# A change to a kernel

A Trainium2 kernel in raw Bass. Each change is traced through the code before it is run; then its result is given, and at the end why.

## The inputs

From the reference program:

~~~python
D_MODEL = 1024
BATCH = 1
SEQ = 256
DEPTH = 2
ATT_HEADS = 8
ATT_QK_DIM = 64
ATT_V_DIM = 2 * ATT_QK_DIM
ATT_QK_WIDTH = ATT_HEADS * 2 * ATT_QK_DIM
ATT_WIDTH = ATT_HEADS * ATT_V_DIM
ROPE_THETA = 10000.0
Q_BLOCK = 128
CONV_WIDTH = 1024
CONV_KERNEL = 31
DN_HEADS = 8
DN_HEAD_DIM = 128
DN_WIDTH = DN_HEADS * DN_HEAD_DIM
DN_SHORT_CONV = 4
DN_CHUNK = 64
N_BRANCHES = 3
RMS_EPS = 1e-6
LN_EPS = 1e-5
IN_WIDTHS = (ATT_QK_WIDTH, ATT_QK_WIDTH, ATT_WIDTH, ATT_WIDTH,
             2 * CONV_WIDTH, CONV_WIDTH,
             DN_WIDTH, DN_WIDTH, DN_WIDTH, DN_WIDTH, DN_HEADS, DN_HEADS,
             N_BRANCHES * D_MODEL)
IN_DIM = sum(IN_WIDTHS)
_first_inputs = first_inputs
_narrow_inputs = first_inputs
CTX_LEN = 256
GRID_W = 64
N_HEADS = 8
N_KV_HEADS = 2
KV_GROUP = N_HEADS // N_KV_HEADS
HEAD_DIM = 128
ATTN_WIDTH = N_HEADS * HEAD_DIM
KV_WIDTH = N_KV_HEADS * HEAD_DIM
ROPE_AXIS_DIM = HEAD_DIM // 2
HYENA_WIDTH = D_MODEL // 2
HYENA_PROJ = 3 * HYENA_WIDTH
def setup_inputs(seed=0):
    out = dict(first_inputs(seed))
    for name, value in second_inputs(seed + 1).items():
        if name != "x":
            out[name + "_2"] = value
    return out
def setup_inputs(seed=0):
    import zlib
    import numpy as np
    out = dict(_drawn_inputs(seed))
    spreads = {}
    factors = {'ctx_2': 5.777,
     'b_mod_2': 5.959,
     'norm_mix_2': 3.162,
     'q_norm_2': 8.0,
     'k_norm_2': 8.0,
     'conv_b_2': 8.0,
     'filt_b1_2': 3.381,
     'filt_b2_2': 4.342,
     'filt_freq_2': 6.013,
     'norm_ffn_2': 2.822}
    for name, (base, spread) in spreads.items():
        noise = np.random.default_rng([zlib.crc32(name.encode()), seed]).standard_normal(out[name].shape)
        drawn = base * np.exp(spread * noise) if base else spread * noise
        out[name] = jnp.asarray(drawn.astype(out[name].dtype))
    for name, factor in factors.items():
        out[name] = (out[name] * factor).astype(out[name].dtype)
    return out
~~~

## The kernel

This version passes the check below. Parts that the changes do not touch are left out, as marked.

~~~python
import math
import numpy as np
import concourse.bass as bass
from concourse import mybir
from contextlib import ExitStack
P = 128
D = 1024
KD = D // P
T = 256
NT = T // P
DEPTH = 2
HEADS = 8
QK_DIM = 64
CONV_K = 31
SHORT_K = 4
# ... lines 16 to 20 left out
N_MOD = 6
# ... lines 22 to 24 left out
TILES = 16
RING = 4
# ... lines 27 to 29 left out
MOD_COLS = 32
MOD_TILES = P // MOD_COLS
# ... lines 32 to 34 left out
def constants():
# ... lines 36 to 41 left out
    c["until"] = (i[:, None] <= i[None, :]) * 1.0
    c["later"] = np.where(i[:, None] <= i[None, :], 0.0, NEG)
    causal = np.where(i[:, None] >= i[None, :], 0.0, NEG)
    c["causal1"] = np.concatenate([np.zeros((P, P)), causal], 1)
    lv = []
    for s in (1, 2, 4, 8, 16, 32, 64):
        lv.append(((i[:, None] // (2 * s) == i[None, :] // (2 * s))
                   & (i[:, None] % (2 * s) < s) & (i[None, :] % (2 * s) >= s)) * 1.0)
    c["levels"] = np.concatenate(lv, 1)
    rot1 = np.zeros((P, P))
    for d in range(P):
        if d % QK_DIM < QK_DIM // 2:
            rot1[d + QK_DIM // 2, d] = -1.0
        else:
            rot1[d - QK_DIM // 2, d] = 1.0
    c["rot1"] = rot1
    c["tab1"] = np.zeros((P, 2 * T))
    rot2 = np.zeros((P, P))
    for d in range(0, P, 2):
        rot2[d + 1, d] = -1.0
        rot2[d, d + 1] = 1.0
    c["rot2"] = rot2
    t = np.arange(T)
    half = P // 2
    inv2 = (10000.0 ** (-np.arange(0, half, 2, dtype=f) / half)).astype(np.float32)
    ang = np.concatenate([(t // 64)[:, None].astype(np.float32) * inv2,
                          (t % 64)[:, None].astype(np.float32) * inv2], 1).astype(f)
    c["cos2"] = np.repeat(np.cos(ang).T, 2, 0)
    c["sin2"] = np.repeat(np.sin(ang).T, 2, 0)
    inv1 = 10000.0 ** (-np.arange(0, QK_DIM, 2, dtype=f) / QK_DIM)
    c["inv1"] = np.tile(inv1, 4)[:, None]
    tt = np.linspace(0.0, 1.0, T)[:, None]
    w = (TWO_PI / T) * np.arange(T)[:, None]
    fr = np.linspace(1e-4, 15, 16)[None, :]
    z = np.concatenate([tt, np.cos(fr * w), -np.sin(fr * w)], 1)
    c["zT"] = np.concatenate([z.T, np.zeros((P - 33, T))], 0)
    deltas = np.abs(np.linspace(math.log(1e-2) / 1.5, math.log(1e-2) / 0.3, HY))
    dec = np.exp(-tt * deltas)
# ... lines 80 to 85 left out
    c["dft_fwd"] = rows(np.concatenate([re, im_n], 1))
# ... lines 87 to 89 left out
    c["dft_bwd"] = rows(np.concatenate([bre, bim], 1))
    ire, iim = 2.0 * np.cos(ph.T) / N_FFT, -2.0 * np.sin(ph.T) / N_FFT
    ire[0] *= 0.5
    iim[0] = np.cos(math.pi * t) / N_FFT
    c["idft"] = rows(np.concatenate([ire, iim], 0))
    for name, v in (("eps6", 1e-6), ("eps5", 1e-5), ("half_pi", math.pi / 2)):
        c[name] = np.full((P, 1), v)
    for name, v in (("lam_init", [0.8 - 0.6 * math.exp(-0.3 * l) for l in range(DEPTH)]),):
        c[name] = np.tile(np.array(v)[None], (P, 1))
    return c
CONST_W = {"until": P, "later": P, "causal1": T, "levels": 7 * P, "rot1": P, "tab1": 2 * T,
           "ident": P, "ones": P, "eps6": 1, "eps5": 1, "half_pi": 1, "lam_init": DEPTH, "inv1": 1, "sel": 2,
           "rot2": P, "cos2": T, "sin2": T, "zT": T, "dft_fwd": NT * N_FFT, "idft": 4 * T,
           "decay": NT * HY, "dft_bwd": NT * N_FFT}
EARLY = ("ident", "rot2")
PARAM_W = {"norm_w": DEPTH * KD, "attn_subln_w": DEPTH, "conv_dw_w": DEPTH * KD * CONV_K,
           "conv_dw_b": DEPTH * KD, "conv_ln_w": DEPTH * KD, "conv_ln_b": DEPTH * KD,
           "dn_conv_w": DEPTH * 24 * SHORT_K, "dn_a_log": DEPTH * HEADS, "dn_dt_bias": DEPTH * HEADS,
           "dn_norm_w": DEPTH, "final_norm_w": KD, "lam_qk": DEPTH * 4 * QK_DIM, "w_ba": DEPTH * KD * 16,
# ... lines 109 to 118 left out
CONST_AT, N_CONST = starts(CONST_W)
N_KEPT = CONST_AT["decay"]
# ... lines 121 to 140 left out
MOD_PARTS = [(0, 3), (3, 5), (5, 6)]
# ... lines 142 to 160 left out
    both = []
    for row, turn, out in zip(spread(rows, len(outs)), spread([None] + turns[:-1], len(outs)), outs):
        both += turn + row + [out]
    both = [x for x in both if x] + turns[-1:]
# ... lines 165 to 202 left out
        add = lambda name, a, b: out.extend((name, l, i) for i in range(a, b))
# ... lines 204 to 221 left out
        add = lambda name, a, b: out.extend((name, l, i) for i in range(a, b))
# ... lines 223 to 235 left out
        for half in range(FF_PARTS[l]):
# ... lines 237 to 246 left out
DRAINED, count = {}, 0
for x in ORDER:
    count += x[0] not in ("dn", "hy2") and x not in LAST_ADDS
    DRAINED[x] = count
TAKEN = [x for x in ORDER if x not in LAST_ADDS
         and (x[0] in ("ag", "c_out", "az", "a_out", "w_out", "oa", "oh", "w_out2", "down")
              or (x[0] in ("gu", "d_out") and x[2] % 2) or (x[0] == "cz" and x[2] >= EARLY_CZ))]
TAKE = {x: q for q, x in enumerate(TAKEN)}
# ... lines 255 to 270 left out
def piece_table():
# ... lines 272 to 289 left out
    for t, m, place, reader, at, own in pieces:
        before = (t // TILES - RING + 1) * TILES
# ... lines 292 to 316 left out
def build(nc, w_stream, params, fw4, pos, xT, ctxT, consts, out):
# ... lines 318 to 325 left out
    with ctx:
# ... lines 327 to 331 left out
        def sem(name):
            if name not in made:
                made[name] = ctx.enter_context(nc.semaphore(name))
            return made[name]
# ... lines 336 to 343 left out
        WB_HI = sb("wb_hi", PARAM_W["w_ba"], dt=F32R)
        WB_LO = prm_r[:, PARAM_AT["w_ba"]:PARAM_AT["w_ba"] + PARAM_W["w_ba"]]
# ... lines 346 to 348 left out
        HL = typed("HL", START["H"], KD, 2 * T)
        HH = sb("HH", KD, 2 * T, dt=F32R)
        rstd = sb("rstd", 2 * T)
        take = sb("take", 4, 2 * T)
        hn = sb("hn", 2048)
        at_buf = sb("at_buf", 3072)
        sq = at_buf[:, 1024:3072]
        big = sb("big", 15616)
# ... lines 357 to 376 left out
        pg = ctx.enter_context(nc.psum_tensor("pg", [P, 4, 512], F32))
        ps = ctx.enter_context(nc.psum_tensor("ps", [P, 4, 512], F32))
        ps_flat = ps[:, :, :].rearrange("p a b -> p (a b)")
        def C(name, at=0, n=None):
            a = CONST_AT[name] + at
            return cst[:, a:a + (n or CONST_W[name])]
        DECAY, DFT_BWD = hn[:, 0:NT * HY], hn[:, NT * HY:NT * (HY + N_FFT)]
        def PR(name, at=0, n=1):
            a = PARAM_AT[name] + at
            return prm[:, a:a + n]
        sc = PR("lam_qk", 0, KD * MOD_COLS).rearrange("p (a b) -> p a b", a=KD)
        ident, ones, eps6, eps5 = C("ident"), C("ones"), C("eps6"), C("eps5")
        tab = C("tab1").rearrange("p (a b) -> p a b", a=2)
# ... lines 390 to 393 left out
            return ap.unsqueeze(2).broadcast_to([P, ap.shape[1], n])
        QK = cut(big, 0, 16, T)
        V = cut(big, 4096, NT, D)
        U = cut(big, 6144, KD, CONV_K - 1 + T)
        DN = cut(big, 8432, 24, T)
        CV = X[:, :, T:2 * T]
        MG = H[:, :, T:2 * T]
        AT_S = cut(at_buf, 0, 2, 2 * T)
        AT_A = cut(at_buf, 1024, 2, 2 * T)
        AT_T = cut(at_buf, 2048, 2, 2 * T)
        CVH, CVL = HH[:, :, T:2 * T], XL[:, :, T:2 * T]
        AOH, AOL = HH[:, :, T:2 * T], cut(big_r, 0, 16, T)
        MGH, MGL = HH[:, :, T:2 * T], HL[:, :, T:2 * T]
# ... lines 407 to 410 left out
        DT0, LT0, IN0, LM0, LM1, TT0, TM, XS = (cut(big, 2048 + j * PAIRS, PAIRS) for j in range(8))
        DT1, LT1, IN1 = (cut(at_buf, 1536 + j * PAIRS, PAIRS) for j in range(3))
        VB, UG, VN = (cut(big, 6144 + j * PAIRS, PAIRS) for j in (0, 1, 3))
        LM = [LM0, LM1]
        DGATE = cut(big, 4096, KD, T)
        KBG, KDEC, NW, S1, QG0, EXR0 = (cut(at_buf, j * 2 * P, 2, P) for j in range(6))
        TT1, QG1, EXR1 = cut(hn, 0, PAIRS), cut(hn, PAIRS, 2, P), cut(hn, PAIRS + 2 * P, 2, P)
# ... lines 418 to 421 left out
        BA_ROWS, BA_T = ps[0:16, 3, 0:T], rstd[0:16, 0:T]
# ... lines 423 to 453 left out
        YFT = sq.rearrange("p (a b) -> p a b", a=4)
# ... lines 455 to 460 left out
        NORM_USER = {1: ("ag", 1, 0), 3: ("k2", 0, 0), 4: ("gu", 0, 0), 5: ("k2", 1, 0), 6: ("gu", 1, 0)}
# ... lines 462 to 465 left out
        ROPE2 = [16, 21]
        IT2 = [[(h, s, b) for h in range(HEADS) for s in range(n) for b in range(NT)] for n in N_SEQ]
        IT2_BASE = [0, len(IT2[0])]
        HIGH_AT = [[NT * n * (h + 1) + LAG + 1 for h in range(HEADS - 1)] for n in N_SEQ]
# ... lines 470 to 475 stand in the diff
        DK_FIRST = 22
        LAST_SILU = 16
        MGQ = H[:, :, T:2 * T]
# ... lines 479 to 485 left out
        def x_done(i, m=KD - 2):
            name, l = {1: ("w_out", 0), 2: ("w_out", 1), 4: ("w_out2", 0), 5: ("down", 0), 6: ("w_out2", 1), 7: ("down", 1)}[i]
            return TAKE[name, l, m + (KD * (FF_PARTS[l] - 1) if name == "down" else 0)] + 1
# ... lines 489 to 491 left out
        def _(sp):
# ... lines 493 to 499 left out
            first, after = slice(0, CONST_AT["tab1"]), slice(early.stop, N_KEPT)
            sp.dma_start(cst[:, first], consts[:, first]).then_inc(sem("tables"), 16)
            sp.dma_start(cst[:, after], consts[:, after]).then_inc(sem("tables"), 16)
# ... lines 503 to 510 left out
        def _(pool):
# ... lines 512 to 530 left out
            def drained(name, l, i):
                ahead(CHUNK[name, l, i])
                pool.wait_ge(sem("drained"), DRAINED[name, l, i])
            def zero_conv_pad():
                pool.memset(U[:, :, 0:CONV_K - 1], 0.0).then_inc(sem("conv_pad"), 1)
            def conv_gate(l):
                for m in range(KD):
                    a, g = taken("ag", l, 2 * m), taken("ag", l, 2 * m + 1)
                    drained("ag", l, 2 * m + 1)
                    pool.tensor_tensor(U[:, m, CONV_K - 1:], take[:, a, 0:T], take[:, g, 0:T], MUL)\
                        .then_inc(sem("take_used"), 2)
            def times_z(name, l, m, branch, high, low):
# ... lines 543 to 545 left out
                else:
                    drained(name, l, m)
# ... lines 548 to 550 left out
                pool.tensor_tensor(low[:, m, :], branch[:, m, :], high[:, m, :].bitcast(F32), SUB).then_inc(sem("take_used"), 1)
# ... lines 552 to 562 left out
            def merge(name, l, m, first):
                g, y = taken(name, l, 2 * m), taken(name, l, 2 * m + 1)
                drained(name, l, 2 * m + 1)
                if first:
                    pool.tensor_tensor(MG[:, m, :], take[:, g, 0:T], take[:, y, 0:T], MUL).then_inc(sem("take_used"), 2)
                else:
                    link(pool.tensor_tensor(take[:, y, 0:T], take[:, g, 0:T], take[:, y, 0:T], MUL))
                    pool.tensor_tensor(MG[:, m, :], MG[:, m, :], take[:, y, 0:T], ADD).then_inc(sem("take_used"), 2)
            def add_to_x(name, l, n, first=0):
                for m in range(KD):
                    if (name, l, first + m) in LAST_ADDS:
                        continue
                    drained(name, l, first + m)
                    pool.tensor_tensor(X[:, m, 0:n], X[:, m, 0:n], take[:, taken(name, l, first + m), 0:n], ADD)\
                        .then_inc(sem("take_used"), 1)
            for l in range(DEPTH):
                if l:
                    pool.wait_ge(sem("take_used"), x_done(l))
# ... lines 581 to 603 left out
                    pool.tensor_tensor(MG[:, m, :], MG[:, m, :], take[:, y, 0:T], ADD).then_inc(sem("take_used"), 1)
# ... lines 605 to 616 left out
                    pool.tensor_tensor(MG2[m][:, 0:n], take[:, g, 0:n], take[:, y, 0:n], MUL).then_inc(sem("take_used"), 2)
# ... lines 618 to 621 left out
                    pool.tensor_tensor(MG2[m][:, 0:n], MG2[m][:, 0:n], take[:, y, 0:n], ADD).then_inc(sem("take_used"), 2)
# ... lines 623 to 629 left out
                            .then_inc(sem("take_used"), 1)
                    add_to_x("down", l, n, KD * part)
        @block.scalar
        def _(act):
# ... lines 634 to 649 left out
            def drain(j, dst, func=ACT.Copy, n=T, scale=1.0):
                act.activation(dst, ready(j)[:, 0:n], func, scale=scale).then_inc(sem("drained"), 1)
            def to_take(name, l, i, func=ACT.Copy, n=T, scale=1.0):
                q = TAKE[name, l, i]
                ahead(CHUNK[name, l, i])
                if q >= 4:
                    act.wait_ge(sem("take_used"), q - 3)
                drain(CHUNK[name, l, i], take[:, q % 4, 0:n], func, n, scale)
            def by_tanh(l, i):
                q = TAKE["c_out", l, i]
                ahead(CHUNK["c_out", l, i])
                act.wait_ge(sem("take_used"), q - 3)
                act.activation(take[:, q % 4, 0:T], ready(CHUNK["c_out", l, i])[:, 0:T], ACT.Tanh, scale=0.5).then_inc(sem("half_tanh"), 1)
                act.wait_ge(sem("half_tanh"), KD * l + i // 2 + 1)
                act.activation(take[:, q % 4, 0:T], take[:, q % 4, 0:T], ACT.Copy, bias=0.5, scale=0.5).then_inc(sem("drained"), 1)
            def drain_fill(items):
                for name, l, i in items:
                    if name == "mod":
                        k = MODS * l + i
                        if k >= 2:
                            act.wait_ge(sem("drained"), DRAINED[MOD_TURNS[k - 2]])
                        act.activation(mod_rows[:, i % 2, :], ready(CHUNK[name, l, i]), ACT.Copy).then_inc(sem("drained"), 1)
# ... lines 672 to 701 left out
            def hyena_in(l, j):
                n, ns = N_TOK[l], N_SEQ[l]
                w = (l * 12 + j) * HY_TAPS
                act.activation((X0, X1, VX)[j // 4][:, j % 4, 0:n], ready(CHUNK["hy2", l, j])[:, 0:n], ACT.Identity,
                               bias=PR("conv_b", l * 12 + j), scale=PR("conv_w", w + 1)).then_inc(sem("hy_first"), 1)
# ... lines 707 to 709 left out
            def inverse_root(dst, sums, eps, scale, done):
                roots[0] += 1
                act.activation(dst, sums, ACT.Ln, bias=eps, scale=scale).then_inc(sem("log_root"), 1)
                act.wait_ge(sem("log_root"), roots[0])
                act.activation(dst, dst, ACT.Exp, scale=-0.5).then_inc(sem(done), 1)
            def norm_square(i, m):
# ... lines 716 to 721 left out
                elif i and m == KD - 1:
                    act.wait_ge(sem("x_last"), (1, 2, 4, 5, 6, 7).index(i) + 1)
                elif i:
                    act.wait_ge(sem("take_used"), x_done(i, m))
# ... lines 726 to 734 left out
            def updates(i, put):
                for m in range(KD + 2):
# ... lines 737 to 739 left out
                        ahead(CHUNK[LAST_OF[i]])
                    if m == KD + 1:
                        log_exp_tables()
# ... lines 743 to 748 stand in the diff
                for k in range(KD):
                    if k == KD // 2:
                        drain_fill(norm_mods(i, "after"))
                    act.wait_ge(sem("normed"), KD * (i - 3) + k + 1)
                    for s in range(n // T):
                        ins = act.activation(HH[:, k, s * T:(s + 1) * T], H[:, k, s * T:(s + 1) * T], ACT.Identity,
                                             bias=mod[:, l, 3 * which * KD + k, s:s + 1])
                    ins.then_inc(sem("h_high"), 1)
            def high_part(i, k):
                act.wait_ge(sem("h_whole"), KD * SPLIT_NORMS.index(i) + k + 1)
                act.activation(HH[:, k, 0:N_NORM[i]], H[:, k, 0:N_NORM[i]], ACT.Copy).then_inc(sem("h_high"), 1)
            def hn_square(src):
                a, b = src.shape[1], src.shape[2]
                act.activation(sq[:, 0:a * b].rearrange("p (a b) -> p a b", a=a), src, ACT.Square)\
                    .then_inc(sem("hn_sq"), 1)
            def hn_root(i, cols, scale, first=0):
# ... lines 765 to 776 left out
            def filter_spectrum(l, parts):
                for ft in parts:
                    act.wait_ge(sem("kf_ready"), 4 * l + ft + 1)
                    act.activation(KFT[:, ft, :], ps[:, KF_BANKS[ft % 2], :], ACT.Copy).then_inc(sem("kf_done"), 1)
            def attention_exp(l, it):
# ... lines 782 to 784 left out
                for m in range(2):
                    ins = act.activation(AT_S[:, i % 2, m * T:m * T + e], AT_S[:, i % 2, m * T:m * T + e], ACT.Exp,
                                         bias=at_m[:, i % 2, m:m + 1], accum_out=at_l[:, i % 2, m:m + 1])
                ins.then_inc(sem("att_exp"), 1)
            def attention_turned(l, it):
# ... lines 790 to 794 left out
                act.activation(AT_T[:, i % 2, 0:e], ps[:, 2, 0:e], ACT.Copy).then_inc(sem("att_turned"), 1)
            def delta_gates(l):
                act.wait_ge(sem("abs_a"), l + 1)
                act.activation(BETA, BA[:, :, 0:HEADS], ACT.Tanh, scale=0.5).then_inc(sem("beta"), 1)
                log_exp_tables()
                act.activation(B1, B1, ACT.Exp, scale=-1.0).then_inc(sem("exp_abs"), 1)
                act.wait_ge(sem("exp_abs"), l + 1)
                act.activation(B2, B1, ACT.Ln, bias=1.0).then_inc(sem("ln_abs"), 1)
                act.wait_ge(sem("ln_abs"), l + 1)
                act.activation(GC, B2, ACT.Exp, scale=-1.0).then_inc(sem("over_abs"), 1)
            def delta_decay(l):
                sums = ready(CHUNK["decay", l, 0])[:, 0:2 * HEADS].rearrange("p (c h) -> p c h", c=NT)
                act.activation(BEG, sums, ACT.Exp)
                act.activation(NGC, sums, ACT.Copy, scale=-1.0).then_inc(sem("drained"), 1)
            def delta_exps(l, u):
# ... lines 810 to 813 left out
                for p in range(4):
                    h, c = 2 * u + p // 2, p % 2
                    ins = act.activation(DT[:, p * P:(p + 1) * P], DT[:, p * P:(p + 1) * P], ACT.Exp,
                                         bias=NGC[:, c, h:h + 1])
                ins.then_inc(sem("d_exp"), 1)
                act.activation(EXRS[u % 2], sums[:, :, 1, :], ACT.Exp).then_inc(sem("d_exr"), 1)
            def delta_turned(l, u):
                act.wait_ge(sem("d_t0"), 4 * l + u + 1)
                act.activation(TM, ps[:, 0, :], ACT.Copy).then_inc(sem("d_tm"), 1)
            def delta(l, u):
# ... lines 824 to 827 left out
                for s in range(1, 7):
                    fill()
                    act.wait_ge(sem("d_x"), 6 * i + s)
                    act.activation(XS, ps[:, 1, :], ACT.Copy).then_inc(sem("d_xs"), 1)
# ... lines 832 to 837 left out
                for hh in range(2):
                    ins = act.activation(VN[:, hh * P:(hh + 1) * P], ps[:, 2, (2 + hh) * P:(3 + hh) * P], ACT.Copy,
                                         scale=BETA[:, 0, 2 * u + hh:2 * u + hh + 1])
# ... lines 841 to 843 left out
                act.activation(S1, ps[:, 3, 0:2 * P].rearrange("p (a b) -> p a b", a=2), ACT.Copy).then_inc(sem("d_s1"), 1)
                fill()
                act.wait_ge(sem("d_v1"), i + 1)
                for hh in range(2):
                    ins = act.activation(VN[:, (2 + hh) * P:(3 + hh) * P], ps[:, 1, hh * P:(hh + 1) * P], ACT.Copy,
                                         scale=BETA[:, 1, 2 * u + hh:2 * u + hh + 1])
# ... lines 850 to 854 left out
                act.activation(DN[:, 2 * u:2 * u + 2, :], ps[:, 3, :].rearrange("p (a b) -> p a b", a=2), ACT.Copy).then_inc(sem("d_out"), 1)
# ... lines 856 to 859 left out
            ahead(0, CHUNK["ag", 0, 1])
# ... lines 861 to 866 left out
            act.activation(WB_HI[:, :], PR("w_ba", 0, PARAM_W["w_ba"]), ACT.Copy).then_inc(sem("wb_high"), 1)
            for l in range(DEPTH):
                for m in range(KD):
                    to_take("ag", l, 2 * m)
# ... lines 871 to 876 stand in the diff
                        act.wait_ge(sem("ang"), 2)
                        act.activation(tab[:, 0, :], RR[:, 0, :], ACT.Sin).then_inc(sem("rope_table"), 1)
                    if l == 0 and m == 3:
                        act.wait_ge(sem("lam_dots"), 1)
                        act.activation(lam[:, 0:4], lam[:, 0:4], ACT.Exp).then_inc(sem("lam_exp"), 1)
                        act.activation(sc[:, :, 0:2], PR("c", 0, 2 * KD).rearrange("p (a b) -> p a b", a=KD), ACT.Silu)\
# ... lines 883 to 888 stand in the diff
                    act.wait_ge(sem("sconv"), 24 * l + j + 1)
                    act.activation(DN[:, j, :], DN[:, j, :], ACT.Silu).then_inc(sem("dn_silu"), 1)
                def half_root(norms, half):
                    hn_root(HN_BASE1(l) + norms[half], 1024, 1.0, 1024)
                for j in range(24):
                    if j in DQ_AT:
                        half_root(DQ_N, DQ_AT.index(j))
                    if j == LN_SQUARE:
                        act.wait_ge(sem("ln_centered"), l + 1)
                        act.activation(hn.rearrange("p (a b) -> p a b", a=KD), CV, ACT.Square).then_inc(sem("ln_sq"), 1)
                    act.activation(DN[:, j, :], ready(CHUNK["dn", l, j])[:, 0:T], ACT.Copy,
                                   scale=PR("dn_conv_w", (24 * l + j) * SHORT_K + SHORT_K - 1)).then_inc(sem("dn_first"), 1)
                    if j % 2 and 1 < j < LAST_SILU + 3:
                        dn_silu(j - 3)
                        dn_silu(j - 2)
                    if j == 12:
                        act.wait_ge(sem("dn_silu"), 24 * l + 8)
                        act.activation(MGQ, DN[:, 0:8, :], ACT.Square).then_inc(sem("hn_sq"), 2)
                    if j == 18:
                        act.wait_ge(sem("dn_silu"), 24 * l + 16)
                        act.activation(sq.rearrange("p (a b) -> p a b", a=8), DN[:, 8:16, :], ACT.Square).then_inc(sem("hn_sq"), 2)
# ... lines 910 to 914 left out
                act.activation(EXA, PR("dn_a_log", l * HEADS, HEADS), ACT.Exp).then_inc(sem("exp_a"), 1)
# ... lines 916 to 921 left out
                for m in range(KD):
                    if m == KD // 2:
                        drain_fill([("cz", l, 2)])
                    act.activation(CV[:, m, :], CV[:, m, :], ACT.Silu, bias=PR("conv_ln_b", l * KD + m),
                                   scale=PR("conv_ln_w", l * KD + m)).then_inc(sem("ln_silu"), 1)
# ... lines 927 to 952 left out
                for m in range(KD):
# ... lines 954 to 957 left out
                    act.activation(DNH[:, m, :], DN[:, m, :], ACT.Copy).then_inc(sem("dn_high"), 1)
# ... lines 959 to 963 left out
                if l == DEPTH - 1:
                    act.dma_start(hn[:, :], consts[:, N_KEPT:]).then_inc(sem("filter_tables"), 16)
                def merged_high(m):
                    act.wait_ge(sem("take_used"), TAKE["d_out", l, 2 * m + 1] + 1)
                    act.activation(MGH[:, m, :], MG[:, m, :], ACT.Copy).then_inc(sem("mg_high"), 1)
# ... lines 969 to 990 left out
            def attention2_exp(i, s):
                n = 2 * T if s == 0 else T
                act.wait_ge(sem("a2_max"), i + 1)
                act.activation(AT_S[:, i % 2, 0:n], ps[:, i % 2, 0:n], ACT.Exp, bias=at_m[:, i % 2, 0:1],
                               scale=P ** -0.5, accum_out=at_l[:, i % 2, 0:1]).then_inc(sem("a2_exp"), 1)
            def attention2_turned(i, s):
# ... lines 997 to 1000 left out
                act.activation(AT_T[:, i % 2, 0:n], ps[:, 2, 0:n], ACT.Copy).then_inc(sem("a2_turned"), 1)
            def attention2_high(l, h):
                act.wait_ge(sem("a2_out"), IT2_BASE[l] + NT * N_SEQ[l] * (h + 1))
                act.activation(A2H[l][h], Q2_[:, h, 0:N_TOK[l]], ACT.Copy).then_inc(sem("a2_high"), 1)
            def gated(name, l, i, m, which):
                q = TAKE[name, l, i]
                ahead(CHUNK[name, l, i])
                act.wait_ge(sem("take_used"), q - 3)
                src = ready(CHUNK[name, l, i])
                for s in range(N_SEQ[l]):
                    ins = act.activation(take[:, q % 4, s * T:(s + 1) * T], src[:, s * T:(s + 1) * T], ACT.Copy,
                                         scale=mod[:, l, which * KD + m, s:s + 1])
                ins.then_inc(sem("drained"), 1)
# ... lines 1014 to 1021 left out
                act.wait_ge(sem("drained"), DRAINED["k2", l, 1])
# ... lines 1023 to 1028 left out
                        act.wait_ge(sem("drained"), DRAINED["q2", l, j])
# ... lines 1030 to 1055 left out
                    act.wait_ge(sem("take_used"), TAKE["oh", l, 2 * m + 1] + 1)
# ... lines 1057 to 1075 left out
                    act.wait_ge(sem("take_used"), TAKE["gu", l, 2 * i + 1] + 1)
# ... lines 1077 to 1096 left out
        def _(dve):
# ... lines 1098 to 1133 left out
            def low_part(i, k):
                n = N_NORM[i]
                dve.wait_ge(sem("h_high"), KD * SPLIT_NORMS.index(i) + k + 1)
# ... lines 1137 to 1177 left out
            def moved_low(i, k, l, which):
                dve.wait_ge(sem("h_high"), KD * SPLIT_NORMS.index(i) + k + 1)
# ... lines 1180 to 1184 left out
            def head_norm(i, dst, gain, pieces=1, first=0):
                a, b = dst.shape[1] // pieces, dst.shape[2]
                dve.wait_ge(sem("hn_rms"), i + 1)
                for q in range(pieces):
                    if q:
                        yield
                    r = (ps_flat if in_place(i) else hn)[:, first + q * a * b:first + (q + 1) * a * b]
# ... lines 1192 to 1194 left out
            def all_of(pieces):
                for piece in pieces:
                    pass
# ... lines 1198 to 1206 stand in the diff
                        w = (l * KD + k) * CONV_K + t
                        acc = ps[:, m // 2 % 2, c * T:(c + 1) * T]
# ... lines 1209 to 1215 stand in the diff
            def sconv(l, j):
                before = (24 * l + j) * (SHORT_K - 2)
                for t in range(1, SHORT_K):
                    for c in range(2):
# ... lines 1220 to 1223 left out
                        else:
                            dve.wait_ge(sem("sconv_step"), before + 2 * (t - 2) + c + 1)
                        ins = dve.scalar_tensor_tensor(DN[:, k, t:T], pg[:, CHUNK["dn", l, k] % 4, 0:T - t], PR("dn_conv_w", w),
# ... lines 1227 to 1253 left out
            def attention_out(l, it):
                i = 2 * HEADS * l + it
                dve.wait_ge(sem("att_o"), i + 1)
                dve.tensor_copy(QK[:, it // 2, (it % 2) * P:(it % 2 + 1) * P], ps[:, 3, 0:P]).then_inc(sem("att_out"), 1)
            def half_norm(l, norms, half, rows, gain):
                all_of(head_norm(HN_BASE1(l) + norms[half], DN[:, rows + 4 * half:rows + 4 * half + 4, :], gain, 1, 1024))
            def early_z(l, m):
                z = EARLY_Z[m % 2]
                dve.wait_ge(sem("ln_silu"), KD * l + m + 1)
                dve.wait_ge(sem("drained"), DRAINED["cz", l, m // 2 * 2 + 1])
# ... lines 1264 to 1267 left out
            def double_z(l, m):
                t = take[:, TAKE["cz", l, m] % 4, 0:T]
                dve.wait_ge(sem("drained"), DRAINED["cz", l, m])
# ... lines 1271 to 1277 left out
            def delta_decay(l):
                dve.wait_ge(sem("drained"), DRAINED["decay", l, 0])
                dve.tensor_scalar(BETA, BETA, 0.5, 0.5, MUL, ADD).then_inc(sem("gates_done"), 1)
                dve.wait_ge(sem("gates_done"), l + 1)
            def level(l, u, s):
                dve.tensor_tensor(LM[s % 2].rearrange("p (a b) -> p a b", a=4), LTS[u % 2].rearrange("p (a b) -> p a b", a=4),
                                  rep(C("levels", s * P, P), 4), MUL).then_inc(sem("d_lm"), 1)
# ... lines 1285 to 1287 left out
                    ins = dve.tensor_scalar(UG[:, p * P:(p + 1) * P], C("until"), G[:, c, h:h + 1], None, MUL)
                ins.then_inc(sem("d_until"), 1)
            q4 = lambda ap: ap.rearrange("p (a b) -> p a b", a=4)
            def pre_decay(l, u):
                dve.wait_ge(sem("d_ug"), 4 * l + u + 1)
                dve.tensor_tensor(q4(DTS[u % 2]), q4(ps[:, 0, :]), rep(C("later"), 4), ADD).then_inc(sem("d_dt"), 1)
# ... lines 1294 to 1305 left out
                link(dve.tensor_tensor(q4(TT), q4(LTS[u % 2]), rep(C("levels", 0, P), 4), MUL))
# ... lines 1307 to 1383 left out
            ahead(CHUNK["ag", 0, 0])
            dve.wait_ge(sem("wb_high"), 1)
            dve.tensor_tensor(WB_LO, PR("w_ba", 0, PARAM_W["w_ba"]), WB_HI[:, :].bitcast(F32), SUB).then_inc(sem("wb_low"), 1)
            link(dve.tensor_copy(POSF, ANGI))
            link(dve.tensor_scalar(RR[:, 1, :], POSF, C("inv1"), None, MUL))
            within_pi(POSF, RR[:, 1, :], T, RR[:, 2, :]).then_inc(sem("ang"), 1)
            within_pi(RR[:, 0, :], RR[:, 1, :], T, RR[:, 2, :], math.pi / 2).then_inc(sem("ang"), 1)
            lqp = RR[:, 1:3, :].rearrange("p a b -> p (a b)")[:, 0:4 * QK_DIM]
            lq = PR("lam_qk", 0, DEPTH * 4 * QK_DIM).rearrange("p (l a d) -> p l a d", a=4, d=QK_DIM)
            for l in range(DEPTH):
                for a in range(2):
                    link(dve.tensor_tensor(lqp[:, (2 * l + a) * QK_DIM:(2 * l + a + 1) * QK_DIM], lq[:, l, 2 * a, :], lq[:, l, 2 * a + 1, :], MUL))
            dve.tensor_reduce(lam[:, 0:4], lqp.rearrange("p (a d) -> p a d", a=4), AX.X, ADD).then_inc(sem("lam_dots"), 1)
            def rope(i, qk, cos, sin):
                if i:
                    dve.wait_ge(sem("rope"), i)
                dve.wait_ge(sem("rot"), i + 1)
                dve.tensor_tensor(cut(at_buf, 0, 2, T), qk, rep(cos, 2), MUL).then_inc(sem("rope_cos"), 1)
                turned = ps[:, 2 + i % 2, :].rearrange("p (a b) -> p a b", a=2)
                link(dve.tensor_tensor(turned, turned, rep(sin, 2), MUL))
                dve.wait_ge(sem("rope_cos"), i + 1)
                dve.tensor_tensor(qk, cut(at_buf, 0, 2, T), turned, ADD).then_inc(sem("rope"), 1)
            def modulation(l, part):
                first, end = (x * KD for x in MOD_PARTS[part])
                dve.wait_ge(sem("drained"), DRAINED["modt", l, end * P // 512 - 1])
                bias = PR("b_mod", l * N_MOD * KD + first, end - first)
                ins = dve.tensor_tensor(mod[:, l, first:end, :], mod[:, l, first:end, :], wide(bias, 2), ADD)
                if part < 2:
                    link(ins)
                    gain = PR(("norm_mix", "norm_ffn")[part], l * KD, KD)
                    ins = dve.scalar_tensor_tensor(gains[:, part, :, :], mod[:, l, first + KD:first + 2 * KD, :], 1.0, wide(gain, 2), ADD, MUL)
                ins.then_inc(sem("mod_done"), 1)
            def filter_argument(l, k):
# ... lines 1417 to 1419 left out
                link(dve.tensor_scalar(F_ARG, ps[0:64, 1, 0:T], PR("filt_b", 3 * l + k)[0:64],
# ... lines 1421 to 1429 left out
            for l in range(DEPTH):
                if l:
                    norm(l, "norm_w", l * KD)
                for m in range(0, KD - 2, 2):
                    all_of(conv31(l, m))
                    if l == 0 and m == 2:
# ... lines 1436 to 1441 left out
                        dve.wait_ge(sem("rope_table"), 1)
# ... lines 1443 to 1448 left out
                for j in range(0, 24, 2):
# ... lines 1450 to 1452 left out
                    if j == LN_SQUARE:
                        dve.wait_ge(sem("ln_sq"), l + 1)
                        dve.tensor_reduce(rstd[:, T:2 * T], hn.rearrange("p (m t) -> p t m", m=KD), AX.X, ADD).then_inc(sem("ln_sq_added"), 1)
# ... lines 1456 to 1464 left out
                    if j == 16:
                        all_of(last)
                        dve.wait_ge(sem("conv_done"), KD * (l + 1))
# ... lines 1468 to 1470 left out
                dve.wait_ge(sem("tables"), 32)
# ... lines 1472 to 1497 left out
                dve.wait_ge(sem("drained"), DRAINED["dz", l, KD - 1])
# ... lines 1499 to 1634 left out
        def _(pe):
            at = {"tile": 0, "free": 0, "chunk": 0, "split": 0, "raw": False}
            def tile(n=1, split=False, low=True):
                t = at["tile"]
                at["tile"] += n
                load, off = divmod(t, TILES)
                if not split and (off == 0 or not at["raw"]):
                    pe.wait_ge(sem(f"weights{load % RING}"), 16 * (load // RING + 1))
                assert off + n <= TILES
                if t in PIECE_OF:
                    if low:
                        low_weights(t)
                    else:
                        pe.wait_ge(sem("high_ready"), PIECES.index(PIECE_OF[t]) + 1)
                if off + n == TILES:
                    at["free"] += 1
                at["raw"] = not split
                cols = slice(off * P, (off + n) * P)
                if not split:
                    return ring[:, load % RING, cols]
                place = at["split"] % HIGHS
                at["split"] += n
                return ring_hi[:, place * P:(place + n) * P], ring_lo[:, load % RING, cols]
# ... lines 1658 to 1673 left out
                        pe.wait_ge(sem("drained"), DRAINED[name, l, i])
            def parts(out, a, b, start, stop):
                first = pe.matmul(out, a[0], b[0], start=start, stop=False)
# ... lines 1677 to 1681 left out
            def chunk_parts(name, l, i, k, rhs, n, arrived=None):
# ... lines 1683 to 1686 left out
                for c in range(k):
# ... lines 1688 to 1690 left out
                    first = None
                    if is_split(name, l, i):
                        first, ins = parts(pg[:, j % 4, 0:n], tile(split=True), rhs(c), c == 0, c == k - 1)
                    elif name == "mod":
                        part = slice(c % MOD_TILES * MOD_COLS, (c % MOD_TILES + 1) * MOD_COLS)
# ... lines 1696 to 1738 left out
                pe.wait_ge(sem("drained"), DRAINED["mod", l, i])
# ... lines 1740 to 1777 left out
                            pe.wait_ge(sem("take_used"), TAKE[z, l, c] + 1)
# ... lines 1779 to 1833 left out
            def rot(i, table, qk):
                if i >= 2:
                    pe.wait_ge(sem("rope"), i - 1)
                pe.matmul(ps[:, 2 + i % 2, :], table, qk, start=True, stop=True).then_inc(sem("rot"), 1)
            def tokens_first(name, l, i, w, tt, n, freed=0):
# ... lines 1839 to 1842 left out
                for k in range(KD):
                    t = slice(tt * P, (tt + 1) * P)
                    first, ins = parts(pg[:, j % 4, 0:n], (HH[:, k, t], HL[:, k, t]), w[k], k == 0, k == KD - 1)
# ... lines 1846 to 1888 left out
            def delta_gates(l):
# ... lines 1890 to 1898 left out
                for k in range(KD):
                    a = slice((l * KD + k) * 16, (l * KD + k + 1) * 16)
                    first, ins = parts(BA_ROWS, (WB_HI[:, a], WB_LO[:, a]), (HH[:, k, 0:T], HL[:, k, 0:T]), k == 0, k == KD - 1)
# ... lines 1902 to 2023 left out
            for l in range(DEPTH):
                hx = parts_of(HH, HL, T)
                pair("ag", l, KD, hx, T, l)
                if l:
                    fill(norm_mods(l, "turns"))
                for i in range(2, 16):
                    chunk("ag", l, i, KD, hx, T)
                for i in range(16):
                    chunk("qk", l, i, KD, hx, T)
                rot1 = lambda jj: rot(8 * l + jj, C("rot1"), QK[:, 2 * jj:2 * jj + 2, :])
                for part in range(4):
                    freed = at["free"]
                    w = [tile(2, split=True) for k in range(KD)]
                    for tt in range(NT):
                        tokens_first("v", l, 2 * part + tt, w, tt, T, freed if tt == 0 else 0)
                    if part == 1:
                        pe.wait_ge(sem("drained"), DRAINED["qk", l, 15])
                        if l == 0:
                            pe.wait_ge(sem("rope_table"), 1)
                            pe.wait_ge(sem("tables"), 32)
                    if part in (1, 2):
                        rot1(2 * part - 2)
                        rot1(2 * part - 1)
                for i in range(24):
                    if i in (1, 2, 5, 6):
                        rot1(ROPES_V + (1, 2, 5, 6).index(i))
                    if i in DQ_AT:
                        half_norm(l, DQ_N, DQ_AT.index(i), MGQ)
                    if i == DK_FIRST:
                        half_norm(l, DK_N, 0, sq.rearrange("p (a b) -> p a b", b=T))
                    if i == LN_MEAN:
                        pe.wait_ge(sem("ln_added"), l + 1)
                        pe.matmul(ps[:, 0, 0:T], ones, rstd[:, 0:T], start=True, stop=True).then_inc(sem("ln_mean"), 1)
# ... lines 2057 to 2118 left out
            for l in range(DEPTH):
# ... lines 2120 to 2124 left out
                def rot2(jj):
                    pe.wait_ge(sem("hn_done"), i + (1 if jj == 0 else 2 if jj < 3 else 3))
                    rot(ROPE2[l] + jj, C("rot2"), Q2_[:, 2 * jj - 2:2 * jj, 0:T] if jj else K2_[:, :, 0:T])
                for j in range(8):
# ... lines 2129 to 2133 left out
                    if j == 5:
                        pe.wait_ge(sem("hn_rms"), i + 1)
                        pe.wait_ge(sem("rope"), ROPE2[l] + 1)
# ... lines 2137 to 2139 left out
                for tt in range(4):
# ... lines 2141 to 2145 left out
                    if tt == 2:
                        pe.wait_ge(sem("rope"), ROPE2[l] + 3)
# ... lines 2148 to 2155 left out
                for k, items in enumerate(att2_fill(l)):
                    i = IT2_BASE[l] + k
                    if k < len(steps):
                        pe.wait_ge(sem("rope"), ROPE2[l] + 2 + steps[k][0] // 2)
                        attention2_scores(i, steps[k])
                    fill(items)
                    if k == LAG:
                        pe.wait_ge(sem("rope"), ROPE2[l] + 5)
# ... lines 2164 to 2218 left out
def lay_out(inp):
# ... lines 2220 to 2306 left out
    turned = lambda x: np.ascontiguousarray(x.reshape(T, KD, P).transpose(2, 1, 0))
# ... lines 2308 to 2328 left out
~~~

## The check

Each version is built for the chip and then run in the instruction-level simulator with its race detector on. The run must end, and the outputs must be finite and agree with the reference within bounds. A version can fail by a data race, a semaphore race, a deadlock, NaN or inf, wrong values, a read of memory that it has not written, or a refusal by the build. The simulator fills memory that was never written with NaN and refuses most reads of bytes that still belong to an earlier tile. The race detector takes semaphore waits and drains, with what follows from them, as order. Queue order serves between TensorE's matmuls and transposes, except in the row-tile case below; on another engine it does not order a compute instruction's write after an earlier compute instruction's read, whatever the distance. It also counts as data races, when nothing orders them, two engines on one PSUM bank and 32-partition quadrant, reads included; two matmuls from different row tiles of one tiling mode into one bank and quadrant; and two Pool instructions in which different Q7 cores both read or both write the same 16 partitions, the cores being counted from each operand's start partition. A wait on an engine's compute instruction covers its earlier compute instructions. Most reads of SBUF or PSUM bytes last written under another tensor's name are refused, padding included.

## Change 1, to the kernel above

~~~diff
--- before.py
+++ after.py
@@ -470,6 +470,7 @@
         DQ_N, DK_N, ATT_N, DO_N = (0, 1), (2, 3), 4, 5
         ROPES_V = 4
         CONV_EARLY = 12
+        CONV_STEPS = 2 * (CONV_K - 1) + (KD - 2) * (CONV_K - 2)
         LN_MEAN = 20
         LN_SQUARE = 22
         DQ_AT = (15, 18)
@@ -743,6 +744,14 @@
                     if m >= 2:
                         norm_square(i, m - 2)
                 norm_root(i)
+            def conv_first(l, m):
+                act.wait_ge(sem("take_used"), TAKE["ag", l, 2 * m + 3] + 1)
+                act.wait_ge(sem("conv_pad"), l + 1)
+                if m >= 4:
+                    act.wait_ge(sem("conv_done"), KD * l + m - 2)
+                for k in (m, m + 1):
+                    act.activation(ps[:, m // 2 % 2, (k - m) * T:(k - m + 1) * T], U[:, k, 0:T], ACT.Identity,
+                                   bias=PR("conv_dw_b", l * KD + k), scale=PR("conv_dw_w", (l * KD + k) * CONV_K)).then_inc(sem("conv_first"), 1)
             def modulate(i, l, which):
                 n = N_NORM[i]
                 act.wait_ge(sem("mod_done"), len(MOD_PARTS) * l + which + 1)
@@ -871,6 +880,8 @@
                     to_take("ag", l, 2 * m + 1, ACT.Sigmoid)
                     if l and m == 0:
                         drain_fill(norm_mods(l, "turns"))
+                    if m == 5:
+                        conv_first(l, 2)
                     if l == 0 and m == 1:
                         act.wait_ge(sem("ang"), 1)
                         act.activation(tab[:, 1, :], POSF, ACT.Sin)
@@ -883,6 +894,8 @@
                             .then_inc(sem("silu_c"), 1)
                 for j in range(16):
                     drain(CHUNK["qk", l, j], QK[:, j, :])
+                    if j in (4, 10):
+                        conv_first(l, 4 if j == 4 else 6)
                 for j in range(8):
                     drain(CHUNK["v", l, j], V[:, j % 2, (j // 2) * T:(j // 2 + 1) * T])
                 def dn_silu(j):
@@ -1198,9 +1211,10 @@
             def conv31(l, m):
                 dve.wait_ge(sem("take_used"), TAKE["ag", l, 2 * m + 3] + 1)
                 dve.wait_ge(sem("conv_pad"), l + 1)
-                before = (l * KD + m) * (CONV_K - 1)
-                for t in range(CONV_K):
-                    if t:
+                before = l * CONV_STEPS + (2 * (CONV_K - 1) + (m - 2) * (CONV_K - 2) if m else 0)
+                first = 1 if m else 0
+                for t in range(first, CONV_K):
+                    if t > first:
                         yield
                     for c in range(2):
                         k = m + c
@@ -1209,7 +1223,10 @@
                         if t == 0:
                             ins = dve.tensor_scalar(acc, U[:, k, 0:T], PR("conv_dw_w", w), PR("conv_dw_b", l * KD + k), MUL, ADD)
                         else:
-                            dve.wait_ge(sem("conv_step"), before + 2 * (t - 1) + c + 1)
+                            if t == first:
+                                dve.wait_ge(sem("conv_first"), (KD - 2) * l + k - 1)
+                            else:
+                                dve.wait_ge(sem("conv_step"), before + 2 * (t - 1 - first) + c + 1)
                             ins = dve.scalar_tensor_tensor(acc if t < CONV_K - 1 else CV[:, k, :], U[:, k, t:t + T],
                                                            PR("conv_dw_w", w), acc, MUL, ADD)
                         ins.then_inc(sem("conv_step" if t < CONV_K - 1 else "conv_done"), 1)
~~~

### Trace

**Step 1. The hunks, in order.**
- Hunk 1 adds `CONV_STEPS = 2 * (CONV_K - 1) + (KD - 2) * (CONV_K - 2)`. With KD=8 and CONV_K=31 this is 60 + 174 = 234, a per-layer count for `conv_step`.
- Hunk 2 adds `conv_first(l, m)` on the scalar queue. It waits on `take_used`, `conv_pad` and, for m >= 4, `conv_done`. It reads `U[:, k, 0:T]` and writes `ps` bank `m // 2 % 2`, columns 0:256 for k=m and 256:512 for k=m+1. Each activation increments the new semaphore `conv_first` by 1.
- Hunk 3 calls `conv_first(l, 2)` inside the `ag` loop at m == 5.
- Hunk 4 calls `conv_first(l, 4)` after qk drain 4 and `conv_first(l, 6)` after qk drain 10.
- Hunk 5 changes the base `before` in `conv31` and starts t at 1 when m > 0.
- Hunk 6 makes the first vector step for m > 0 wait on `conv_first` instead of `conv_step`.

**Step 2. Does the `conv_step` arithmetic hold?** For m=0, t runs 0 to 30. Steps 0 to 29 increment `conv_step`, 30 per channel and 60 for the pair. For m=2, 4 and 6, t runs 1 to 30. Steps 1 to 29 increment it, 58 per pair.

The bases in layer 0 are therefore 0, 60, 118 and 176, ending at 234. The formula gives 60 + (m-2)*29, which is 60, 118 and 176, and layer 1 starts at 234.

At m=2, t=2, c=0 the wait is `before + 2 * (t - 1 - first) + c + 1` = 60 + 0 + 1 = 61, the first increment of t=1. At t=30, c=1 it is 60 + 56 + 2 = 118, the last increment of t=29. At m=0, t=1, c=0 it is 1. The counts agree with the increments.

**Step 3. Does the `conv_first` count match?** The increments per layer are six, for k=2 to 7 in order. The wait is `(KD - 2) * l + k - 1`: k=2 gives 1, k=3 gives 2, k=7 gives 6, and layer 1 with k=2 gives 7. Each wait names exactly the activation that wrote that k's half. Only the scalar queue increments this semaphore, and always in that order, so no different increment can meet a wait early.

**Step 4. Are the operands legal and written?** The activation takes SBUF input, an fp32 PSUM output and `[P,1]` bias and scale pointers, which the Trainium skill's ScalarE page allows. It computes scale*U + bias, the value the old `tensor_scalar` with `MUL, ADD` gave.

`U[:, k, 0:T]` covers 30 pad columns and the first 226 gated columns. The pad is ordered by `conv_pad >= l + 1`. The gated columns for k up to m+1 are ordered by `take_used >= TAKE["ag", l, 2*m+3] + 1`; for m=2 that is ag 7, gate m=3, which writes `U[:, 3, ...]`. The data read is present.

**Step 5. Can the scalar queue block for ever?** At ag iteration m=5 it has already drained ag 0 to 11, and it waits only for the gate on ag 6 and 7, which needs earlier drains. At j == 4 it waits for `conv_done >= 8l + 2`, supplied by `conv31(l, 0)`, which waits for nothing later on the scalar queue. At j == 10 it waits for 8l + 4, supplied by `conv31(l, 2)`, whose two `conv_first` increments were issued in the ag loop. On the printed lines no cycle appears. Lines 1436 to 1448 of the vector queue are left out, so waits there cannot be examined.

**Step 6. Is the bank free when the scalar engine starts writing it?** For m=4 the bank is 0, last used by `conv31(l, 0)`, whose two t=30 instructions read `acc` and raise `conv_done` to 8l + 2. That is the value waited for, so reads and writes of bank 0 have completed. For m=6 the bank is 1, last used by `conv31(l, 2)`, ending at 8l + 4, again the value waited for. For m=2, bank 1 is written while the vector engine runs `conv31(l, 0)` on bank 0, a different bank. Earlier layer users of bank 1 lie mostly in left-out lines and are not judged. Entry into the bank is guarded.

**Step 7. Is the second activation ordered against the first vector step on the same bank?** In layer 0 with m=2, the scalar queue issues:
- A2: k=2, writes `ps[:, 1, 0:256]`, `conv_first` becomes 1.
- A3: k=3, writes `ps[:, 1, 256:512]`, `conv_first` becomes 2.

The vector queue in `conv31(0, 2)`, at t = first = 1, issues:
- c=0, k=2: `dve.wait_ge(sem("conv_first"), (KD - 2) * l + k - 1)` = wait for 1, then `scalar_tensor_tensor` reading and writing `acc = ps[:, 1, 0:256]`.
- c=1, k=3: wait for 2, then `ps[:, 1, 256:512]`.

The c=0 instruction needs only A2. A wait covers an engine's earlier compute instructions, not later ones, so A3 is outside it. The columns are disjoint, but a bank is 512 fp32 values: both halves are bank 1, and both operands span all 128 partitions, hence all four quadrants. The Trainium skill's PSUM page states that two engines on one bank and quadrant collide even at disjoint columns, and that hardware does not arbitrate.

**Step 8. Could another wait order A3 before the c=0 step?** The other waits at the head of `conv31(0, 2)` are `take_used >= TAKE["ag", 0, 7] + 1` and `conv_pad >= 1`. The first comes from the Pool gate on ag 7, which depends on the scalar drain of ag 7, issued before A2; it says nothing of A3. Immediately before stands `all_of(conv31(0, 0))`, which for m=0 takes the `t == 0` branch and then only `conv_step` waits. The call `all_of(conv31(l, m))` for m=0 and m=2 follows one another in the loop with only the `l == 0 and m == 2` block after the second call. So no printed wait reaches A3.

The reverse order does not exist either: A3 waits for nothing on the vector queue, since `conv_done` is tested only for m >= 4. In practice `conv31(0, 0)` is long and A3 may well have finished by then, but that is timing and no semaphore expresses it.

**Step 9. The other pairs.** For m=4, k=4 waits for 3 while k=5's activation into bank 0 is still free to run; the shape repeats. For m=6 the same holds in bank 1, subject to left-out waits. Later steps are safe, since t=1, c=1 waits for the second activation.

**Step 10. Weighing.** Counts, values, operands and progress hold. The fault is a missing order between the k=m+1 activation and the k=m vector step in one PSUM bank, present at m=2 in the first layer on printed lines alone. The forecast is that the race detector reports a PSUM bank conflict between the scalar and vector engines on bank 1 of `ps`, before any output is compared.

Verdict before the run: it fails with a data race (chance of passing: 7 in 100).

### Result

The version failed with a data race.

~~~text
PsumBankConflict: PSUM bank conflict (core 0): DVE READ(ps) and the earlier Activation WRITE(ps) both use PSUM bank 5, partitions 0-31, and nothing orders them: the earlier instruction is Activation instruction #52 and engine DVE is only synchronized with Activation instructions through #51.
Prior Instruction I-1919 : ACT Activation out=[dt.float32@ps_set+768:[[2048, 128], [1, 256]]] in=[dt.float32@big_set+7002:[[15616, 128], [1, 256]], dt.float32@prm_set+517:[[2220, 128], [1, 1]], dt.float32@prm_set+111:[[2220, 128], [1, 1]], 0] func=ActivationFunctionType.Identity  update:S[conv_first]++1
Current Instruction I-6813 : DVE TensorScalarPtr wait:S[conv_first]>=1 out=[dt.float32@ps_set+512:[[2048, 128], [1, 256]]] in=[dt.float32@big_set+6717:[[15616, 128], [1, 256]], dt.float32@prm_set+81:[[2220, 128], [1, 1]], dt.float32@ps_set+512:[[2048, 128], [1, 256]]] op0=AluOpType.mult reverse0=False op1=AluOpType.add reverse1=False apply_transpose=False is_tensor_scalar_addr=False is_scalar_tensor_tensor=True is_tensor_tensor_scan=False negate_second_output=False  update:S[conv_step]++1
~~~

## Trying a fix

Step 7 found it: I-6813, at `ps` offset 512, waits for `conv_first` 1, while I-1919, at offset 768, raises it to 2. Bank 5 is `ps` bank 1. Waiting for the pair's second count, `m` per layer, also mends m=4.

~~~diff
--- before.py
+++ after.py
@@ -1225,5 +1225,5 @@
                         else:
                             if t == first:
-                                dve.wait_ge(sem("conv_first"), (KD - 2) * l + k - 1)
+                                dve.wait_ge(sem("conv_first"), (KD - 2) * l + m)
                             else:
                                 dve.wait_ge(sem("conv_step"), before + 2 * (t - 1 - first) + c + 1)
~~~

In layer 0 the pairs now wait for 2, 4 and 6, and in layer 1 for 8, 10 and 12, so both activations are done before the vector engine enters the bank. The scalar queue issues each pair together with no vector wait between them, so no cycle is added. The left-out users of bank 1 before layer 1 remain a risk, though the norm likely orders them through the `ag` matmuls. A pass is likely. Chance of passing: 88 in 100.

The patched version passed the check.

The pass confirms that nothing else of the change breaks the check: the counts, both layers and the bank's earlier users, whose order the forecast called likely from left-out lines, all passed. The version was not run on a chip. The patch cures the fault, and the edited line serves m=2, 4 and 6. It gives up only the racy overlap of a pair's second activation with its first vector step; the c=1 wait now repeats c=0's.

## Why change 1 failed

The deciding rule stands in the stated check and in the Trainium skill's PSUM page: two engines on one bank and quadrant conflict, whatever the columns. Before the change the vector engine wrote both halves itself at t = 0, so no second engine worked on the pair's accumulators.

By the same page, if the two overlap on a chip, `PSUM_COLLISION` is raised, colliding reads mostly return wrong data, and a colliding scalar or vector write is mostly dropped unless it collides only with a read. Whether they overlap in time has not been measured.

The trace in hindsight. The verdict's forecast was right, and steps 7 and 8 decided it. Step 5 has two slips without effect: at m=5 the scalar queue also waits for `conv_pad`, and line 1442 of the vector queue, the `rope_table` wait, is printed. Step 6 closes with "Entry into the bank is guarded", which is more than it showed, as it had left the earlier users of bank 1 unjudged. Step 8's "A3 waits for nothing on the vector queue" holds for A3's own waits only: in layer 0 the scalar queue waits for `ang` and `lam_dots` before it, but the vector instructions that raise these stand before `conv31`, so the conclusion is unchanged.

Recounted: bases 0, 60, 118 and 176, ending at 234; the failing version's `conv_first` waits, 1 to 6 in layer 0 and 7 at layer 1, k=2; `conv_done` waits 8l + 2 and 8l + 4; 226 gated columns. All agree.

The failing run settles that nothing else ordered the pair. Step 5's doubt about left-out vector waits and step 6's about earlier users of bank 1 are answered by the pass of the patched version, which differs from the failing one in a single wait: the run ended, and no further conflict was reported. The message did not name step 9's pairs at m=4 and m=6; the patched line covers them too.

To carry over. When two engines use one PSUM bank, check that every two of their accesses that share a 32-partition quadrant are ordered, one way or the other, reads and disjoint columns included. A wait for the write of an instruction's own columns does not cover a later write to other columns of the bank.
